# A change to a kernel

A Trainium2 kernel in raw Bass for eight cores. Each change is traced through the code before it is run; then its result is given, and at the end why.

## The inputs

From the reference program:

~~~python
D_MODEL = 1024
BATCH = 1
SEQ = 1024
DEPTH = 2
N_MIXERS = 2
N_FNET = (DEPTH + 1) // 2
N_RWKV = DEPTH // 2
FNET_GROUPS = 4
FNET_GROUP_DIM = D_MODEL // FNET_GROUPS
HEAD_DIM = 64
N_HEADS = D_MODEL // HEAD_DIM
N_DIR = 2
R_DECAY = max(32, int(round(1.8 * D_MODEL ** 0.5 / 32)) * 32)
R_AAA = max(32, int(round(1.8 * D_MODEL ** 0.5 / 32)) * 32)
R_GATE = max(32, int(round(0.6 * D_MODEL ** 0.8 / 32)) * 32)
D_FF = 256 * ((8 * D_MODEL // 3 + 255) // 256)
CONV_WIDTH = 3
RMS_EPS = 1e-6
GN_EPS = 64e-5
L2_EPS = 1e-12
kernel_name = 'hybrid_fnet_rwkv7_encoder'
_drawn_inputs = setup_inputs
def setup_inputs(seed: int = 0) -> dict:
    key = jax.random.key(seed)
    ks = iter(jax.random.split(key, 32))
    nrm = lambda shape, scale: jax.random.normal(next(ks), shape, jnp.float32) * scale
    uni = lambda shape, lo, hi: jax.random.uniform(next(ks), shape, jnp.float32, lo, hi)
    d = D_MODEL
    return {
        'x': nrm((BATCH, SEQ, d), 1.0),
        'norm_mix_g': 1.0 + nrm((DEPTH, d), 0.05),
        'norm_ffn_g': 1.0 + nrm((DEPTH, d), 0.05),
        'norm_final_g': 1.0 + nrm((d,), 0.05),
        'fnet_w_o': nrm((N_FNET, d, d), d ** -0.5),
        'fnet_b_o': nrm((N_FNET, d), 0.01),
        'rwkv_mu': uni((N_RWKV, 2, 6, d), 0.0, 0.5),
        'rwkv_w_rkv': nrm((N_RWKV, 3, d, d), d ** -0.5),
        'rwkv_w0': uni((N_RWKV, N_DIR, d), -6.0, -1.0),
        'rwkv_w1': nrm((N_RWKV, N_DIR, d, R_DECAY), d ** -0.5),
        'rwkv_w2': nrm((N_RWKV, N_DIR, R_DECAY, d), 0.1 * R_DECAY ** -0.5),
        'rwkv_a0': nrm((N_RWKV, N_DIR, d), 0.1),
        'rwkv_a1': nrm((N_RWKV, N_DIR, d, R_AAA), d ** -0.5),
        'rwkv_a2': nrm((N_RWKV, N_DIR, R_AAA, d), R_AAA ** -0.5),
        'rwkv_g1': nrm((N_RWKV, d, R_GATE), d ** -0.5),
        'rwkv_g2': nrm((N_RWKV, R_GATE, d), R_GATE ** -0.5),
        'rwkv_k_k': 0.85 + nrm((N_RWKV, d), 0.05),
        'rwkv_k_a': 1.0 + nrm((N_RWKV, d), 0.05),
        'rwkv_r_k': nrm((N_RWKV, N_HEADS, HEAD_DIM), 0.1),
        'rwkv_ln_w': 1.0 + nrm((N_RWKV, d), 0.05),
        'rwkv_ln_b': nrm((N_RWKV, d), 0.01),
        'rwkv_w_o': nrm((N_RWKV, d, d), d ** -0.5),
        'ffn_w_in': nrm((DEPTH, d, 2 * D_FF), d ** -0.5),
        'ffn_conv_w': nrm((DEPTH, CONV_WIDTH, 2 * D_FF), CONV_WIDTH ** -0.5),
        'ffn_conv_b': nrm((DEPTH, 2 * D_FF), 0.01),
        'ffn_w_out': nrm((DEPTH, D_FF, d), D_FF ** -0.5),
    }
def setup_inputs(seed=0):
    import zlib
    import numpy as np
    out = dict(_drawn_inputs(seed))
    spreads = {}
    factors = {'fnet_b_o': 4.031,
     'rwkv_w1': 8.0,
     'rwkv_w2': 8.0,
     'rwkv_a0': 3.952,
     'rwkv_ln_w': 2.882,
     'rwkv_ln_b': 21.933,
     'ffn_conv_b': 5.827}
    for name, (base, spread) in spreads.items():
        noise = np.random.default_rng([zlib.crc32(name.encode()), seed]).standard_normal(out[name].shape)
        drawn = base * np.exp(spread * noise) if base else spread * noise
        out[name] = jnp.asarray(drawn.astype(out[name].dtype))
    for name, factor in factors.items():
        out[name] = (out[name] * factor).astype(out[name].dtype)
    return out
~~~

## The kernel

This version passes the check below. Parts that the changes do not touch are left out, as marked.

~~~python
from contextlib import ExitStack
import numpy as np
import concourse.bass as bass
from concourse import mybir
F32 = mybir.dt.float32
F32R = mybir.dt.float32r
I32 = mybir.dt.int32
ALU = mybir.AluOpType
ACT = mybir.ActivationFunctionType
AX = mybir.AxisListType
P = 128
D = 1024
S = 1024
KT = D // P
HALF = 512
GROUPS = 4
# ... lines 17 to 22 left out
HD = 64
NZ = 2
CH = 64
NCH = S // CH
# ... lines 27 to 52 left out
    def sb(self, name, shape, dt=F32):
        return self.stack.enter_context(self.nc.sbuf_tensor(f"{self.stage}_{name}", shape, dt))
    def ps(self, name, shape, dt=F32):
# ... lines 56 to 58 left out
def after(eng, sem, count):
    if not (isinstance(count, int) and count <= 0):
        eng.wait_ge(sem, count)
# ... lines 62 to 68 left out
    for dst, src in ahead:
        sp.dma_start(dst, src).then_inc(done, 16)
    sp.wait_ge(done, 16 * len(ahead))
def identity(pool, idn, done, count):
    pool.memset(idn[:, :], 0.0).then_inc(done, 1)
    pool.wait_ge(done, count + 1)
    pool.affine_select(out=idn[:, :], in_=idn[:, :], compare_op=ALU.not_equal, fill=1.0, base=0, pattern=[[-1, P]],
                       channel_multiplier=1).then_inc(done, 1)
# ... lines 77 to 94 left out
def fnet(nc, sems, io, h, x_hi, x_lo, rstd, ahead):
# ... lines 96 to 107 left out
    te, to = ([h[:, 2 * u + i, :].rearrange("p (g d) -> p g d", g=GROUPS) for u in range(2)] for i in range(2))
# ... lines 109 to 116 left out
    with Buffers(nc, "fn", sems) as b:
# ... lines 118 to 140 left out
        ps = b.ps("ps", [P, 8, HALF])
# ... lines 142 to 156 left out
        with nc.Block() as block:
# ... lines 158 to 221 left out
            def _(act):
# ... lines 223 to 260 left out
                def spread(n):
                    u = n % 2
                    act.wait_ge(s["wf"], 2 * n + 2)
                    after(act, s["pe_n"], n - 1)
                    act.copy(w_hi[u], wf[u]).then_inc(s["w_hi"], 1)
# ... lines 266 to 418 left out
            def _(pe):
# ... lines 420 to 478 left out
                small = ps[:, 7, 0:2 * GROUPS].rearrange("p (g n) -> p g n", g=GROUPS)
# ... lines 480 to 483 left out
                small = ps[:, 7, 2 * GROUPS:2 * GROUPS + 2]
# ... lines 485 to 832 left out
def mix_project(nc, sems, old_sems, put_sems, io, scr, fetch, kall, h, rstd, w_hi, w_lo, w, gain, mu, pick, spare):
# ... lines 834 to 840 left out
    with Buffers(nc, "mp", sems) as b:
# ... lines 842 to 854 left out
        ps = b.ps("ps", [P, 8, HALF])
# ... lines 856 to 899 left out
        left, turns, stored = {}, {}, {}
# ... lines 901 to 1136 left out
OWN = CH * 2
BLOCKS = S // OWN
NPOS = NCH - OWN // CH
# ... lines 1140 to 1142 left out
def states(nc, sems, old_sems, put_sems, s_first, io, scr, fetch, keys, first, k_o, hn_o, wide_h, v_o, hid_o, r_o, g_o, early_tile, pc_o,
           edge):
    NB, LEN = CH // 16, NPOS * CH
    NTB = LEN // P
    BP = 2 * NB * NPOS
    HL, HH = slice(0, HD), slice(HD, P)
    half = (HL, HH)
    NPAIR = NPOS // 2
# ... lines 1151 to 1164 left out
    with Buffers(nc, "st", sems) as b:
# ... lines 1166 to 1169 left out
        kk, sq, inv, sg, ag, ep = (once[:, int(bounds[n]):int(bounds[n + 1])] for n in range(6))
# ... lines 1171 to 1195 left out
        LF, DI = ([early_tile[:, n * LEN:(n + 1) * LEN].rearrange("p (n t) -> p n t", t=CH), b.sb(f"{name}1", [P, NPOS, CH])]
# ... lines 1197 to 1202 left out
        M, Y2, Y0 = (mid_[:, n * LEN:(n + 1) * LEN].rearrange("p (n t) -> p n t", t=CH) for n in range(3))
        BT = b.sb("BT", [P, NPOS, HD])
        sub, tri, prod = (b.sb(n, [BP, 16, 16]) for n in ("sub", "tri", "prod"))
# ... lines 1206 to 1223 left out
        pm = b.ps("pm", [P, 2, 8, CH])
# ... lines 1225 to 1280 left out
        MEM_FIRST, MEM_DONE = 7, 33
# ... lines 1282 to 1319 left out
        with nc.Block() as block:
            @block.sync
            def _(sp):
# ... lines 1323 to 1329 left out
                def load_receptance(n):
# ... lines 1331 to 1334 left out
                    for tile_, dst, k, c in pieces(n):
                        src = io["w_rkv"][0, k.start * P:k.stop * P, tile_ * P + c.start:tile_ * P + c.stop]
                        sp.dma_start(dst, src.rearrange("(k p) n -> p k n", p=P)).then_inc(s_w0[tile_], 16)
                def send_blocks(t):
                    q = t % 2
                    sp.wait_ge(s["gd"], taken["L", t, 1][1])
                    for hh in range(2):
                        for k in range(NB):
                            p0 = HD * hh + 16 * k
# ... lines 1344 to 1349 left out
                def return_blocks(t):
# ... lines 1351 to 1356 left out
                    for hh in range(2):
                        for k in range(NB):
                            p0 = HD * hh + 16 * k
# ... lines 1360 to 1390 left out
            def _(pool):
                done = [0]
                def ordered(make):
                    after(pool, s["mem"], done[0])
                    make().then_inc(s["mem"], 1)
                    done[0] += 1
# ... lines 1397 to 1401 left out
                ordered(lambda: pool.affine_select(out=idn[:, :], in_=idn[:, :], compare_op=ALU.not_equal, fill=1.0, base=0,
                                                   pattern=[[-1, P]], channel_multiplier=1))
# ... lines 1404 to 1411 left out
                ordered(lambda: pool.affine_select(out=tri[:, :, :], in_=tri[:, :, :], compare_op=ALU.not_equal, fill=1.0,
                                                   base=0, pattern=[[-1, 16], [1, 16]], channel_multiplier=0))
                for hh in range(2):
                    eye = one[half[hh], hh, :]
                    ordered(lambda eye=eye: pool.affine_select(out=eye, in_=eye, compare_op=ALU.not_equal, fill=1.0, base=0,
                                                               pattern=[[-1, HD]], channel_multiplier=1))
                    up, lw = upper[half[hh], :], lower[half[hh], :]
                    of = off[half[hh], :].rearrange("p (a b) -> p a b", b=16)
                    ordered(lambda up=up: pool.affine_select(out=up, in_=up, compare_op=ALU.is_ge, fill=0.0, base=-1,
                                                             pattern=[[1, CH]], channel_multiplier=-1))
                    ordered(lambda lw=lw: pool.affine_select(out=lw, in_=lw, compare_op=ALU.is_ge, fill=0.0, base=-1,
                                                             pattern=[[-1, CH]], channel_multiplier=1))
                    ordered(lambda of=of: pool.affine_select(out=of, in_=of, compare_op=ALU.is_ge, fill=0.0, base=-1,
                                                             pattern=[[16, NB], [0, 16]], channel_multiplier=-1))
# ... lines 1426 to 1430 left out
                ordered(lambda: pool.affine_select(out=flip[:, :], in_=flip[:, :], compare_op=ALU.not_equal, fill=1.0, base=1 - P,
                                                   pattern=[[1, P]], channel_multiplier=1))
# ... lines 1433 to 1446 left out
                def values(t):
# ... lines 1448 to 1452 left out
                    src = scr["vrow"][0:LEN, t * P:(t + 1) * P].rearrange("(n s) (h i) -> s n h i", s=CH, h=2)
# ... lines 1454 to 1490 left out
            def _(act):
# ... lines 1492 to 1564 left out
                def own_keys():
                    act.wait_ge(s_own_key, 16 * EDGE)
                    tail = kg[:, EDGE - 1, :].rearrange("p (k t) -> p k t", t=CH)
                    for dst, k0, k1 in ((k_o, 0, KT), (hid_o, KT, KT + 2)):
                        for c, src in edges(kg, 1, k0, k1):
                            act.copy(dst[:, :, c], src).then_inc(s["own"], 1)
                        act.copy(dst[:, :, WIN - 1:WIN], tail[:, k0:k1, CH - 1:CH]).then_inc(s["own"], 1)
                def body(i, early, mid, late, linked):
                    t = i + 2
                    def steps(*places):
                        for n in places if linked else ():
                            carry(i - 1, n)
                            if i == KT and n == 12:
                                act.wait_ge(s["gate"], 1)
                                for dst, src in taken_out(g_o, g_bank):
                                    act.copy(dst, src).then_inc(s["end"], 1)
                    if i == -1:
                        act.wait_ge(s["mem"], MEM_DONE)
# ... lines 1583 to 1609 left out
                    if early:
                        act.wait_ge(s["dve"], V_N * t + V_NORM)
                        after(act, s["dve"], V_N * (t - 1) + V_K)
                        act.copy(inv[:, :].rearrange("p (k h d) -> p k h d", h=2, d=HD),
                                 norm[:, :, :].unsqueeze(3).to_broadcast([P, NTB, 2, HD])).then_inc(s["act"], 1)
# ... lines 1615 to 1658 left out
            def _(dve):
# ... lines 1660 to 1671 left out
                dve.wait_ge(s["mem"], MEM_FIRST)
# ... lines 1673 to 1677 left out
                def take(kind, t, g):
                    at = place[kind, t, g]
                    dve.wait_ge(s["gram"], at + 1)
                    src = pg[:, at % 2, 0:NPAIR, :]
                    if kind == "L":
                        after(dve, s["merge"], M_N * (t - 2) + m_place["M", 1] + 1)
                        dve.tensor_tensor(pairs(LF[t % 2][:, :, :])[:, :, g, :], src,
                                          upper[:, :].unsqueeze(1).to_broadcast([P, NPAIR, CH]), ALU.mult).then_inc(s["gd"], 1)
                    else:
                        after(dve, s["merge"], M_N * t)
                        dve.tensor_tensor(slots(AR)[:, :, 1 + g, :], src,
                                          lower[:, :].unsqueeze(1).to_broadcast([P, NPAIR, CH]), ALU.mult).then_inc(s["gd"], 1)
                def substitute(t, rows):
                    if 1 in rows:
                        dve.wait_ge(s["rd"], 16 * t + 16)
                        after(dve, s["iw"], 16 * t)
                    for r in rows:
                        after(dve, s["sub"], 30 * t + 2 * (r - 1))
                        dve.tensor_tensor(prod[:, 0:r, 0:r], tri[:, 0:r, 0:r].rearrange("p s j -> p j s"),
                                          sub[:, 0:r, r:r + 1].rearrange("p s o -> p o s").to_broadcast([BP, r, r]),
                                          ALU.mult).then_inc(s["sub"], 1)
                        dve.wait_ge(s["sub"], 30 * t + 2 * r - 1)
                        dve.tensor_reduce(tri[:, r, 0:r], prod[:, 0:r, 0:r], AX.X, ALU.add).then_inc(s["sub"], 1)
                    if 15 in rows:
                        dve.wait_ge(s["sub"], 30 * t + 30)
                        dve.sem_inc(s["inv"], 1)
                def add(kind, dst, i, g):
                    at = m_place[kind, g]
                    dve.wait_ge(s["merge"], M_N * i + at + 1)
                    dve.tensor_tensor(dst[:, UNITS[g], :], pm[:, at % 2, 0:size(UNITS[g]), :], Y0[:, UNITS[g], :],
                                      ALU.add).then_inc(s["md"], 1)
                def operator(i, n):
                    g, odd = n // 2, n % 2
                    at = m_place["O", n]
                    dve.wait_ge(s["merge"], M_N * i + at + 1)
                    after(dve, s["link"], NPOS * (i - 1))
                    shape = [P, size(PAIRED[g]), 2, HD]
                    dve.tensor_tensor(ops[i % 2][:, odd::2, :, :][:, PAIRED[g]], pairs(pm[:, at % 2, 0:size(UNITS[g]), :]),
                                      one[:, :, :].unsqueeze(1).to_broadcast(shape), ALU.add).then_inc(s["md"], 1)
# ... lines 1717 to 1755 left out
                def own_inputs():
# ... lines 1757 to 1761 left out
                    for c, src in edges(hg, 2, 0, KT):
                        dve.tensor_copy(wide_h[:, :, c], src).then_inc(s["wide"], 1)
# ... lines 1764 to 1799 left out
                def own_bk(z, some=range(4)):
# ... lines 1801 to 1803 left out
                    dve.wait_ge(s["merge"], M_N * (KT - 1))
                    for n in some:
                        f, src, hh = 2 + n // 2, (ag_o[z], sg_o[z])[n // 2], n % 2
# ... lines 1807 to 1822 left out
                def own_edges():
# ... lines 1824 to 1829 left out
                    dve.wait_ge(s["we"], NZ)
# ... lines 1831 to 1849 left out
                def body(i, early, mid, late, linked):
# ... lines 1851 to 1854 left out
                    if i == -1:
                        dve.wait_ge(s["mem"], MEM_DONE)
# ... lines 1857 to 1904 left out
            def _(pe):
                pe.wait_ge(s["mem"], MEM_FIRST)
# ... lines 1907 to 1918 left out
                def within(kind, t, g):
# ... lines 1920 to 1933 left out
                    mm.then_inc(s["gram"], 1)
                def merge(t, *kinds):
                    lf, di, x = LF[t % 2], DI[t % 2], abk[t % 2]
                    factors = {"M": (lf, di), "Y0": (di, BT), "Y1": (M, Y0), "Y2": (M, Y1), "Y3": (M, Y2)}
                    needs = {"M": (), "Y0": (), "Y1": ("M", "Y0"), "Y2": ("Y1",), "Y3": ("Y2",), "O": ("Y3",)}
                    for at, (kind, g) in enumerate(merges):
                        if kind not in kinds:
                            continue
                        gg = g // 2 if kind == "O" else g
                        sem, value = m_taken[merges[at - 2]]
                        after(pe, s[sem], per_tile[sem] * (t if at >= 2 else t - 1) + value if at >= 2 or t else 0)
                        for need in needs[kind]:
                            sem, value = m_taken[need, gg]
                            pe.wait_ge(s[sem], per_tile[sem] * t + value)
                        if kind == "M":
                            pe.wait_ge(s["f"], t + 1)
                            pe.wait_ge(s["ir"], 128 * t + 128)
                        if kind == "Y0":
                            pe.wait_ge(s["ga"], taken["B", t, 1][1])
                        if kind == "O":
                            pe.wait_ge(s["gd"], taken["R", t, 1][1])
                        for n in range(size(UNITS[gg])):
                            j = UNITS[gg].start + n
                            if kind == "O":
                                h = half[g % 2]
                                for a in range(2):
                                    pe.matmul(pm[half[a], at % 2, n, :], AR[h, j, a, :], Y3[h, j, :], start=n == 0, stop=False)
                                continue
                            for h in half:
                                mm = pe.matmul(pm[h, at % 2, n, :], factors[kind][0][h, j, :], factors[kind][1][h, j, :],
                                               start=True, stop=True)
                        for j in range(UNITS[gg].start, UNITS[gg].stop) if kind == "O" else ():
                            hh, c = j % 2, j - j % 2 + g % 2
                            mm = pe.matmul(pm[half[1 - hh], at % 2, j - UNITS[gg].start, :], x[:, 2, c, :], one[:, hh, :], start=False,
                                           stop=j + 2 >= UNITS[gg].stop)
                        mm.then_inc(s["merge"], 1)
# ... lines 1970 to 1986 left out
                def own_hidden():
                    pe.wait_ge(s["v"], 3)
                    pe.wait_ge(s["mem"], MEM_DONE)
# ... lines 1990 to 2011 left out
                def own_norm():
                    pe.wait_ge(s["mem"], MEM_DONE)
# ... lines 2014 to 2054 left out
                def body(i, early, mid, late, linked):
                    t = i + 2
                    left = iter(range(NPOS))
# ... lines 2058 to 2151 left out
def own_output(nc, sems, io, y_o, before, last, edge, bonus, g_o, h_o, h2, n2, ahead):
    (ask, step_in, br, kv) = edge
    HL, HH = slice(0, HD), slice(HD, P)
    with Buffers(nc, "oo", sems) as b:
# ... lines 2156 to 2166 left out
        pm = b.ps("pm", [P, KT, 256])
# ... lines 2168 to 2185 left out
        with nc.Block() as block:
# ... lines 2187 to 2230 left out
            def _(act):
# ... lines 2232 to 2235 left out
                act.activation(sd[:, :, :], pm[:, :, 0:WIN], ACT.Sqrt, bias=eps[:, 0:1]).then_inc(s_a, 1)
# ... lines 2237 to 2275 left out
def own_feed_forward(nc, sems, io, out, out_stored, h2, n2, w, wo, c, gain):
    RW = FF_RING
    in_view = io["ffn_in"][1].rearrange("(k p) n -> p k n", p=P)
    with Buffers(nc, "of", sems) as b:
# ... lines 2280 to 2304 left out
        with nc.Block() as block:
# ... lines 2306 to 2319 left out
            def _(pool):
# ... lines 2321 to 2323 left out
                pool.affine_select(out=idn[:, :], in_=idn[:, :], compare_op=ALU.not_equal, fill=1.0, base=0,
                                   pattern=[[-1, P]], channel_multiplier=1).then_inc(s_mem, 1)
# ... lines 2326 to 2357 left out
            def _(act):
                def spread(i):
                    after(act, s_wo[i % RW], 16 * (i // RW))
                    after(act, s_dn, i - 1)
                    act.copy(wo_hi[i % 2][:, :, :], wo[i % RW][:, :, :]).then_inc(s_whi, 1)
# ... lines 2363 to 2419 left out
                    f = slice(hf * HALF, (hf + 1) * HALF)
                    dve.scalar_tensor_tensor(y[:, f], dn[:, hf, :], stat[:, 2:3], gain[:, f], ALU.mult, ALU.mult).then_inc(s_n, 1)
                dve.wait_ge(s_n, 3)
                dve.sem_inc(s_n, 1)
def recurrence(nc, sems, old_sems, s_first, scr, pc, first, St, spare, G, BK, ask, y_o, before):
    NP = NZ * KT
    NCH = OWN // CH
    NB = CH // 16
    G, BK = ([t[:, n] for n in range(OWN // CH)] for t in (G, BK))
    with Buffers(nc, "wkv", sems) as b:
        SV = [b.sb(f"SV{i}", [P, NP, 2, HD]) for i in range(2)]
# ... lines 2431 to 2445 stand in the diff
        off = b.sb("off", [P, CH])
        pg = b.ps("pg", [P, 2, 4, P])
        pm = b.ps("pm", [P, 2, 8, CH])
        pq = b.ps("pq", [P, 2, 8, CH])
# ... lines 2450 to 2464 stand in the diff
                def load(n, q):
                    after(sp, s["pe_x"], 2 * n - 2)
                    after(sp, s["pe_y"], 2 * n - 2)
                    after(sp, s["pe_s"], 2 * n - 2)
                    after(sp, s["tr"], 4 * n - 4)
                    for hh in range(2):
# ... lines 2471 to 2504 stand in the diff
                def ordered(make):
                    after(pool, s["mem"], done[0])
                    make().then_inc(s["mem"], 1)
                    done[0] += 1
                ordered(lambda: pool.memset(mask[:, :, :], 1.0))
                for hh in range(2):
                    for f in range(2):
                        mk = mask[HD * hh:HD * hh + HD, f, :]
                        ordered(lambda mk=mk, f=f: pool.affine_select(
                            out=mk, in_=mk, compare_op=ALU.is_ge, fill=0.0, base=f - 1, pattern=[[1, CH]],
                            channel_multiplier=-1))
# ... lines 2516 to 2532 stand in the diff
                        ordered(lambda hh=hh, q=q: pool.memset(LR[q][other[hh], :, 1 + hh, :], 0.0))
                pool.wait_ge(s["mem"], MEM_DONE)
                for n in range(NCH):
                    q = n % 2
                    pool.wait_ge(s[f"vt{q}"], 64 * (n // 2) + 64)
                    for hh in range(2):
                        after(pool, s["vc"], 2 * n + hh)
                        pool.tensor_copy(UV[q][other[hh], :, hh, :], SV[q][other[hh], :, hh, :]).then_inc(s["vc"], 1)
                pool.wait_ge(s["vc"], 2 * NCH)
                for n in range(NCH):
                    pool.wait_ge(s["tri"], 16 * n + 16)
                    after(pool, s["f"], n)
                    after(pool, s["pe_m"], 2 * n)
                    pool.tensor_tensor(F[:, :, :], LR[n % 2][:, :, 0, :], off[:, :].unsqueeze(1).to_broadcast([P, NP, CH]),
# ... lines 2547 to 2549 left out
            def _(pe):
                def gram(n, q):
                    for u in range(4):
                        bank = pairs_of_banks[u % 2]
                        after(pe, s["tri"], 16 * n + 4 * u - 4)
                        for k in range(4):
                            for hh in range(2):
                                mm = pe.matmul(bank[hh][:, k * P:(k + 1) * P], BK[q][half[hh], 4 * u + k, :, :],
                                               G[q][half[hh], 4 * u + k, hh, :, :], start=True, stop=True)
                                if k == 3:
                                    mm.then_inc(s["gram"], 1)
                def turn(n, q):
                    for u, bank in enumerate((py, pm)):
                        after(pe, s["bt"], 4 * n + 2 * u - 2)
                        for k in range(8):
                            for hh in range(2):
                                mm = pe.transpose(bank[:, hh, k, :],
                                                  BK[q][half[hh], 8 * u + k, :, :].rearrange("p f t -> p (f t)"),
                                                  idn[half[hh], half[hh]])
                                if k == 7:
                                    mm.then_inc(s["tr"], 1)
                def small(out, lhs, rhs):
                    for k in range(8):
                        for hh in range(2):
# ... lines 2574 to 2584 stand in the diff
                    after(pe, s["sv"], 4 * n)
                    pe.wait_ge(s["in"], 3)
                    for g in range(2):
                        after(pe, s["sum"], 2 * n + g - 1)
                        for k in range(8):
                            for hh in range(2):
                                j = 8 * g + k
# ... lines 2592 to 2606 stand in the diff
                            for hh in range(2):
                                j = 8 * g + k
                                mm = pe.matmul(pq[half[hh], g, k, :], BT[q][:, j, hh, :], UV[q][:, j, hh, :],
                                               start=True, stop=True)
                        mm.then_inc(s["pe_s"], 1)
                    for g in range(2):
                        after(pe, s["y"], 2 * n + g - 1)
                        pe.wait_ge(s["bt"], 4 * NCH)
                        for k in range(8):
                            j = 8 * g + k
                            for hh in range(2):
                                pe.matmul(py[half[hh], g, k, :], SV[q][:, j, hh, :], G[q][:, j, hh, 1, :], start=True,
                                          stop=False)
                            for hh in range(2):
                                mm = pe.matmul(py[half[hh], g, k, :], UV[q][:, j, hh, :], LR[q][:, j, 1 + hh, :],
                                               start=False, stop=True)
                        mm.then_inc(s["pe_y"], 1)
                for n in range(NCH):
                    gram(n, n % 2)
                    pe.wait_ge(s["mem"], MEM_IDN)
                    turn(n, n % 2)
                pe.wait_ge(s["tri"], 16 * NCH)
                pe.wait_ge(s_first, 16 * NZ)
                for j in range(NP):
                    for h in half:
                        mm = pe.matmul(pg[h, 0, 0, j:j + 1], first[h, j, :], ask[h, j // KT, j % KT:j % KT + 1], start=True,
# ... lines 2633 to 2640 stand in the diff
                def turned(n, q):
                    for g in range(4):
                        hh, j0 = g % 2, 8 * (g // 2)
                        act.wait_ge(s["tr"], 4 * n + g + 1)
                        after(act, s["pe_s"], 2 * n - 2)
                        act.copy(BT[q][:, j0:j0 + 8, hh, :], (py, pm)[g // 2][:, hh, :, :]).then_inc(s["bt"], 1)
                def merged(n):
# ... lines 2648 to 2655 stand in the diff
                        act.wait_ge(s["pe_x"], 2 * n + g + 1)
                        act.copy(X[:, gs, :], pq[:, g, :, :]).then_inc(s["x"], 1)
# ... lines 2658 to 2665 stand in the diff
                        after(act, s["pe_y"], 2 * n)
                        for hh in range(2):
                            act.copy(SV[1 - q][half[hh], gs, hh, :], St[half[hh], gs, :]).then_inc(s["sv"], 1)
                    for g in range(2):
                        gs = slice(8 * g, 8 * g + 8)
                        act.wait_ge(s["pe_y"], 2 * n + g + 1)
                        act.copy(y_o[:, n, gs, :], py[:, g, :, :]).then_inc(s["y"], 1)
                act.wait_ge(s_first, 16 * NZ)
                for hh in range(2):
# ... lines 2675 to 2684 stand in the diff
                def triangles(n, q, some):
                    for g in some:
                        hh, j0 = g % 2, 4 * (g // 2)
                        dve.wait_ge(s["gram"], 8 * n + g + 1)
                        bank = pairs_of_banks[g // 2 % 2][hh]
                        for part, dst in ((other[hh], G[q][other[hh], j0:j0 + 4, hh, :, :]),
                                          (half[hh], LR[q][half[hh], j0:j0 + 4, 0:2 + hh:1 + hh, :])):
                            mk = mask[part, :, :].unsqueeze(1).to_broadcast([HD, 4, 2, CH])
# ... lines 2693 to 2716 stand in the diff
                        after(dve, s["st"], 2 * n + g - 1)
                        dve.tensor_tensor(sum_[:, gs, :], pq[:, g, :, :], St[:, gs, :], ALU.add).then_inc(s["sum"], 1)
                        dve.wait_ge(s["sum"], 2 * n + g + 1)
                        after(dve, s["sv"], 4 * n)
                        decay = pc[:, bass.ds(n, 1), gs].rearrange("p c j -> p (c j)").unsqueeze(2).to_broadcast([P, 8, HD])
                        dve.tensor_tensor(St[:, gs, :], sum_[:, gs, :], decay, ALU.mult).then_inc(s["st"], 1)
                dve.wait_ge(s["mem"], MEM_MASK)
# ... lines 2724 to 2738 stand in the diff
    "fnet_gain": (P, D), "fnet_fold": (D, D), "fnet_nyq": (P, D), "fnet_b": (P, KT),
    "mix_gain": (P, KT), "ffn_gain": (2, P, KT), "final_gain": (P, D),
    "mu": (6, P, KT, 2), "w_rkv": (3, D, D), "w1": (D, NZ * RANK), "w2": (NZ * RANK, D),
    "a1": (D, NZ * RANK), "a2": (NZ * RANK, D), "g1": (D, RG), "g2": (RG, D), "vec": (P, 7, KT), "bias": (P, D),
    "ln": (P, 2, KT), "w_o": (D, D), "ffn_in": (2, D, 2 * DFF), "ffn_out": (2, DFF, D), "ffn_conv": (2, P, 2 * FT, 4),
    "turned": (P, S), "dirs": (P, NPOS * CH), "rows": (P, NPOS * CH), "go_on": (P, NPOS), "pick": (P, BLOCKS),
    "place": (P, 2 * S // P), "gather": (P, G_VALUE + 1), "inside": (P, WIN),
}
WHOLE = ("turned", "place", "gather")
def program(nc, io, out):
    scr = {n: nc.dram_tensor(f"scr_{n}", list(shape), F32, kind="Internal").ap() for n, shape in {
# ... lines 2750 to 2757 stand in the diff
    with ExitStack() as shared:
        out_stored = shared.enter_context(nc.semaphore("out_stored"))
        everywhere = shared.enter_context(nc.sbuf_tensor("everywhere", [P, KT * S + S], F32))
        fetch = shared.enter_context(nc.sbuf_tensor("fetch", [P, G_VALUE + 1], I32))
        h = everywhere[:, 0:KT * S].rearrange("p (k t) -> p k t", k=KT)
        rstd = everywhere[:, KT * S:]
        kall = everywhere[:, 0:NPOS * LINE].rearrange("p (n k t) -> p n k t", k=KT + 2, t=CH)
        first_sems, mix_sems, put_sems, states_sems, later_sems = (Semaphores(nc) for _ in range(5))
        def act_pair(b, name, shape):
            return b.sb(name + "_hi", shape, F32R), b.sb(name + "_lo", shape, F32R)
        with Buffers(nc, "l0", first_sems) as top:
# ... lines 2769 to 2780 left out
            feed_forward(nc, first_sems, "f0", h, rstd, ff_gain, x_hi, x_lo, ff_w, io["ffn_in"][0], io["ffn_out"][0], taps,
                         scr["h"].rearrange("(c p) (k t) -> c p k t", p=P, t=CH), ahead, io["w_rkv"][1],
                         [mix_w[:, 0, :], mix_w[:, 1, :]] + [t[:, :, :].rearrange("p k n -> p (k n)") for t in ff_w])
            mix_project(nc, mix_sems, first_sems, put_sems, io, scr, fetch, kall, h, rstd, x_hi, x_lo, mix_w, mix_gain, mu, pick, ff_w)
        first_sems.free()
        with Buffers(nc, "l1", later_sems) as top:
            first = top.sb("first", [P, NZ * KT, HD])
            k_o = top.sb("k_o", [P, KT, WIN])
            widths = [KT * (WIN + 2), KT * WIN, KT * (WIN + 2), KT * WIN, KT * WIN, 2 * WIN]
            spare = top.sb("own", [P, sum(widths)])
# ... lines 2791 to 2795 left out
            pc = top.sb("pc", [P, OWN // CH, NZ * KT])
            edge = [top.sb(n, [P, NZ, KT] + more) for n, more in (("ask", []), ("step", [2]), ("br", []), ("kv", []))]
            early_tile = top.sb("early", [P, 5 * NPOS * CH])
            s_first = put_sems.make("st_s_first")
            states(nc, states_sems, mix_sems, put_sems, s_first, io, scr, fetch, everywhere, first, k_o, hn_o, wide_h, v_o, hid_o, r_o, g_o,
# ... lines 2801 to 2807 left out
            recurrence(nc, later_sems, states_sems, s_first, scr, pc, first, last, spare[:, widths[0] + widths[1]:], G, BK, edge[0], y_o, before)
# ... lines 2809 to 2859 left out
    for z, on in enumerate((ahead, ~ahead)):
# ... lines 2861 to 2888 left out
def layout(x, norm_mix_g, norm_ffn_g, norm_final_g, fnet_w_o, fnet_b_o, rwkv_mu, rwkv_w_rkv, rwkv_w0, rwkv_w1,
# ... lines 2890 to 2894 left out
    half, last = by_group[:, 0:P], np.zeros((P, D), np.float32)
# ... lines 2896 to 2921 left out
def kernel(**inputs):
# ... lines 2923 to 2933 left out
    for name, shape in INPUTS.items():
        assert maps[0][name].shape == shape, (name, maps[0][name].shape, shape)
        io[name] = nc.dram_tensor(name, list(shape), I32 if name in WHOLE else F32, kind="ExternalInput").ap()
# ... lines 2937 to 2940 left out
~~~

## The check

Each version is built for the chip and then run in the instruction-level simulator with its race detector on. The run must end, and the outputs must be finite and agree with the reference within bounds. A version can fail by a data race, a semaphore race, a deadlock, NaN or inf, wrong values, a read of memory that it has not written, or a refusal by the build. The simulator fills memory that was never written with NaN and refuses most reads of bytes that still belong to an earlier tile.

## Change 1, to the kernel above

~~~diff
--- before.py
+++ after.py
@@ -2431,15 +2431,15 @@
         UV = [b.sb(f"UV{i}", [P, NP, 2, HD]) for i in range(2)]
         LR = [b.sb(f"LR{i}", [P, NP, 3, CH]) for i in range(2)]
         BT = [b.sb(f"BT{i}", [P, NP, 2, HD]) for i in range(2)]
-        sub = b.sb("sub", [P, 16, 16])
-        inv = b.sb("inv", [P, 16, 16])
+        sub = [b.sb(f"sub{i}", [P, 16, 16]) for i in range(2)]
+        inv = b.sb("inv", [P, 2, 16, 16])
         prod = b.sb("prod", [P, 16, 16])
-        DI = b.sb("DI", [P, NP, CH])
+        DI, DIt = ([b.sb(f"{n}{i}", [P, NP, CH]) for i in range(2)] for n in ("DI", "DIt"))
         F = b.sb("F", [P, NP, CH])
-        M = b.sb("M", [P, NP, CH])
-        DIt = b.sb("DIt", [P, NP, CH])
-        invt = b.sb("invt", [P, 16, 16])
-        U1, U2, U3 = (b.sb(f"U{i}", [P, NP, HD]) for i in range(3))
+        M = (b.sb("M", [P, NP, CH]), DI[0])
+        invt = sub
+        U1, U2 = (b.sb(f"U{i}", [P, NP, HD]) for i in range(2))
+        U3 = U1
         X, sum_ = (spare[:, i * NP * HD:(i + 1) * NP * HD].rearrange("p (j t) -> p j t", t=HD) for i in range(2))
         idn = b.sb("idn", [P, P])
         mask = b.sb("mask", [P, 2, CH])
@@ -2450,15 +2450,21 @@
         py = b.ps("py", [P, 2, 8, CH])
         pairs_of_banks = ([pg[:, n, :, :].rearrange("p k c -> p (k c)") for n in range(2)],
                           [pq[:, n, :, :].rearrange("p k c -> p (k c)") for n in range(2)])
-        names = ("mem", "in", "vt0", "vt1", "gram", "tri", "tr", "bt", "wr", "rd", "sub", "inv", "iw", "ir", "f", "pe_m", "m",
-                 "pe_x", "x", "pe_u1", "u1", "pe_u2", "u2", "pe_u3", "u3", "pe_u", "u", "vc", "pe_s", "sum", "st", "sv", "pe_y",
+        names = ("mem", "in", "vt0", "vt1", "gram", "tri", "tr", "bt", "wr0", "wr1", "rd0", "rd1", "sub", "inv", "iw0",
+                 "iw1", "ir0", "ir1", "irt0", "irt1", "f", "pe_m", "m", "uv", "pe_x", "x", "pe_u1", "u1", "pe_u2", "u2", "pe_u3", "u3", "pe_u", "u", "vc", "pe_s", "sum", "st", "sv", "pe_y",
                  "y", "ask", "before")
         s = {n: b.sem(f"s_{n}") for n in names}
-        MEM_MASK, MEM_IDN, MEM_DONE = 5, 7, 18
+        MEM_MASK, MEM_IDN, MEM_INV, MEM_DONE = 5, 7, 10, 21
         HL = slice(0, HD)
         HH = slice(HD, P)
         half = (HL, HH)
         other = (HH, HL)
+        def send_half(eng, n, hh):
+            eng.wait_ge(s["tri"], 16 * n + 16)
+            for k in range(NB):
+                p0 = HD * hh + 16 * k
+                eng.dma_start(scr["blocks"][n, hh, k].rearrange("j s t -> s j t"),
+                              LR[n][p0:p0 + 16, :, 0, 16 * k:16 * k + 16]).then_inc(s[f"wr{n}"], 16)
         with nc.Block() as block:
             @block.sync
             def _(sp):
@@ -2471,34 +2477,34 @@
                         for z, rows in enumerate((scr["vrow"][NPOS * CH:S, :], scr["own_vt"])):
                             vsrc = rows[n * CH:(n + 1) * CH, :].rearrange("s (t h i) -> s t h i", t=KT, h=2)
                             sp.dma_start(SV[q][other[hh], z * KT:(z + 1) * KT, hh, :], vsrc[:, :, hh, :]).then_inc(s[f"vt{q}"], 16)
-                def exchange(n, q):
+                def take_in(n):
+                    sp.wait_ge(s[f"wr{n}"], 128)
+                    sp.dma_start(sub[n][:, :, :].rearrange("p s t -> p (s t)"),
+                                 scr["blocks"][n].rearrange("h k j s t -> (h k j) (s t)")).then_inc(s[f"rd{n}"], 16)
+                def put_back(n):
+                    sp.wait_ge(s["inv"], n + 1)
+                    for name, t in (("inverse", inv[:, n, :, :]), ("inverse_t", invt[n][:, :, :])):
+                        sp.dma_start(scr[name][n].rearrange("h k j s t -> (h k j) (s t)"),
+                                     t.rearrange("p s t -> p (s t)")).then_inc(s[f"iw{n}"], 16)
+                def spread(n, dst, name, landed):
+                    sp.wait_ge(s[f"iw{n}"], 32)
                     for hh in range(2):
-                        sp.wait_ge(s["tri"], 16 * n + 16)
                         for k in range(NB):
                             p0 = HD * hh + 16 * k
-                            sp.dma_start(scr["blocks"][hh, k].rearrange("j s t -> s j t"),
-                                         LR[q][p0:p0 + 16, :, 0, 16 * k:16 * k + 16]).then_inc(s["wr"], 16)
-                    sp.wait_ge(s["wr"], 128 * n + 128)
-                    after(sp, s["inv"], n)
-                    sp.dma_start(sub[:, :, :].rearrange("p s t -> p (s t)"),
-                                 scr["blocks"].rearrange("h k j s t -> (h k j) (s t)")).then_inc(s["rd"], 16)
-                    sp.wait_ge(s["inv"], n + 1)
-                    sp.dma_start(scr["inverse"].rearrange("h k j s t -> (h k j) (s t)"),
-                                 inv[:, :, :].rearrange("p s t -> p (s t)")).then_inc(s["iw"], 16)
-                    sp.dma_start(scr["inverse_t"].rearrange("h k j s t -> (h k j) (s t)"),
-                                 invt[:, :, :].rearrange("p s t -> p (s t)")).then_inc(s["iw"], 16)
-                    sp.wait_ge(s["iw"], 32 * n + 32)
-                    after(sp, s["pe_u"], 2 * n)
-                    for dst, src in ((DI, "inverse"), (DIt, "inverse_t")):
-                        for hh in range(2):
-                            for k in range(NB):
-                                p0 = HD * hh + 16 * k
-                                sp.dma_start(dst[p0:p0 + 16, :, 16 * k:16 * k + 16],
-                                             scr[src][hh, k].rearrange("j s t -> s j t")).then_inc(s["ir"], 16)
+                            sp.dma_start(dst[n][p0:p0 + 16, :, 16 * k:16 * k + 16],
+                                         scr[name][n, hh, k].rearrange("j s t -> s j t")).then_inc(s[f"{landed}{n}"], 16)
                 for n in range(NCH):
                     load(n, n % 2)
                 for n in range(NCH):
-                    exchange(n, n % 2)
+                    send_half(sp, n, 0)
+                    take_in(n)
+                sp.wait_ge(s["mem"], MEM_DONE)
+                put_back(0)
+                spread(0, DI, "inverse", "ir")
+                put_back(1)
+                spread(0, DIt, "inverse_t", "irt")
+                spread(1, DI, "inverse", "ir")
+                spread(1, DIt, "inverse_t", "irt")
             @block.gpsimd
             def _(pool):
                 done = [0]
@@ -2516,17 +2522,18 @@
                 ordered(lambda: pool.memset(idn[:, :], 0.0))
                 ordered(lambda: pool.affine_select(out=idn[:, :], in_=idn[:, :], compare_op=ALU.not_equal, fill=1.0,
                                                    base=0, pattern=[[-1, P]], channel_multiplier=1))
-                ordered(lambda: pool.memset(inv[:, :, :], 0.0))
-                ordered(lambda: pool.affine_select(out=inv[:, :, :], in_=inv[:, :, :], compare_op=ALU.not_equal,
-                                                   fill=1.0, base=0, pattern=[[-1, 16], [1, 16]],
-                                                   channel_multiplier=0))
+                ordered(lambda: pool.memset(inv[:, :, :, :], 0.0))
+                for n in range(2):
+                    ordered(lambda n=n: pool.affine_select(out=inv[:, n, :, :], in_=inv[:, n, :, :], compare_op=ALU.not_equal,
+                                                           fill=1.0, base=0, pattern=[[-1, 16], [1, 16]],
+                                                           channel_multiplier=0))
                 ordered(lambda: pool.memset(off[:, :], 1.0))
                 for hh in range(2):
                     mk = off[HD * hh:HD * hh + HD, :].rearrange("p (a b) -> p a b", b=16)
                     ordered(lambda mk=mk: pool.affine_select(
                         out=mk, in_=mk, compare_op=ALU.is_ge, fill=0.0, base=-1, pattern=[[16, NB], [0, 16]],
                         channel_multiplier=-1))
-                for t in (DI, DIt):
+                for t in (*DI, *DIt):
                     ordered(lambda t=t: pool.memset(t[:, :, :], 0.0))
                 for hh in range(2):
                     for q in range(2):
@@ -2574,11 +2581,12 @@
                             mm = pe.matmul(out(half[hh], k), lhs(half[hh], k), rhs(half[hh], k), start=True, stop=True)
                     return mm
                 def merge(n):
-                    pe.wait_ge(s["ir"], 256 * n + 256)
+                    pe.wait_ge(s[f"ir{n}"], 128)
                     pe.wait_ge(s["f"], n + 1)
                     pe.wait_ge(s["bt"], 4 * NCH)
+                    after(pe, s["u3"], 2 * n)
                     for g in range(2):
-                        small(lambda h, k: pm[h, g, k, :], lambda h, k: DI[h, 8 * g + k, :],
+                        small(lambda h, k: pm[h, g, k, :], lambda h, k: DI[n][h, 8 * g + k, :],
                               lambda h, k: F[h, 8 * g + k, :]).then_inc(s["pe_m"], 1)
                 def advance(n, q, landed):
                     pe.wait_ge(s[f"vt{q}"], landed)
@@ -2592,15 +2600,20 @@
                                 mm = pe.matmul(pq[half[hh], g, k, :], G[q][:, j, hh, 0, :], SV[q][:, j, hh, :],
                                                start=True, stop=True)
                         mm.then_inc(s["pe_x"], 1)
-                    for out, ps, left, right, need in (("pe_u1", pm, M, X, "x"), ("pe_u2", pq, M, U1, "u1"),
-                                                       ("pe_u3", pm, M, U2, "u2"), ("pe_u", pq, DIt, U3, "u3")):
+                    for out, ps, left, right, need in (("pe_u1", pm, M[n], X, "x"), ("pe_u2", pq, M[n], U1, "u1"),
+                                                       ("pe_u3", pm, M[n], U2, "u2"), ("pe_u", pq, DIt[n], U3, "u3")):
+                        if out == "pe_u":
+                            pe.wait_ge(s[f"irt{n}"], 128)
                         for g in range(2):
                             pe.wait_ge(s["m"], 2 * n + 2)
                             pe.wait_ge(s[need], 2 * n + g + 1)
                             small(lambda h, k: ps[h, g, k, :], lambda h, k: left[h, 8 * g + k, :],
                                   lambda h, k: right[h, 8 * g + k, :]).then_inc(s[out], 1)
+                    if n + 1 < NCH:
+                        merge(n + 1)
                     for g in range(2):
-                        pe.wait_ge(s["u"], 4 * n + 2 * g + 2)
+                        pe.wait_ge(s["u"], 2 * n + g + 1)
+                        pe.wait_ge(s["uv"], 2 * n + g + 1)
                         pe.wait_ge(s["vc"], 2 * n + 2)
                         pe.wait_ge(s["bt"], 4 * NCH)
                         for k in range(8):
@@ -2633,8 +2646,8 @@
                                        stop=True)
                 mm.then_inc(s["ask"], 1)
                 pe.wait_ge(s["mem"], MEM_DONE)
+                merge(0)
                 for n in range(NCH):
-                    merge(n)
                     advance(n, n % 2, 64 * (n // 2 + 1))
             @block.scalar
             def _(act):
@@ -2648,8 +2661,7 @@
                     for g in range(2):
                         gs = slice(8 * g, 8 * g + 8)
                         act.wait_ge(s["pe_m"], 2 * n + g + 1)
-                        after(act, s["pe_u"], 2 * n)
-                        act.copy(M[:, gs, :], pm[:, g, :, :]).then_inc(s["m"], 1)
+                        act.copy(M[n][:, gs, :], pm[:, g, :, :]).then_inc(s["m"], 1)
                 def advanced(n, q):
                     for g in range(2):
                         gs = slice(8 * g, 8 * g + 8)
@@ -2658,8 +2670,9 @@
                     for g in range(2):
                         gs = slice(8 * g, 8 * g + 8)
                         act.wait_ge(s["pe_u"], 2 * n + g + 1)
-                        for hh in range(2):
-                            act.copy(UV[q][half[hh], gs, hh, :], pq[half[hh], g, :, :]).then_inc(s["u"], 1)
+                        act.copy(UV[q][HL, gs, 0, :], pq[HL, g, :, :]).then_inc(s["u"], 1)
+                    if n + 1 < NCH:
+                        merged(n + 1)
                     for g in range(2):
                         gs = slice(8 * g, 8 * g + 8)
                         act.wait_ge(s["st"], 2 * n + g + 1)
@@ -2675,10 +2688,11 @@
                     act.copy(SV[0][half[hh], :, hh, :], first[half[hh], :, :]).then_inc(s["in"], 1)
                 for n in range(NCH):
                     turned(n, n % 2)
+                    send_half(act, n, 1)
                 act.wait_ge(s["ask"], 1)
                 act.copy(before[:, :, :].rearrange("p z k -> p (z k)"), pg[:, 0, 0, 0:NP]).then_inc(s["before"], 1)
+                merged(0)
                 for n in range(NCH):
-                    merged(n)
                     advanced(n, n % 2)
             @block.vector
             def _(dve):
@@ -2693,24 +2707,27 @@
                             dve.tensor_tensor(dst, bank[part, :].rearrange("p (j f t) -> p j f t", f=2, t=CH), mk,
                                               ALU.mult).then_inc(s["tri"], 1)
                 def substitute(n):
-                    dve.wait_ge(s["rd"], 16 * n + 16)
-                    after(dve, s["iw"], 32 * n)
+                    dve.wait_ge(s[f"rd{n}"], 16)
                     for t in range(1, 16):
                         after(dve, s["sub"], 30 * n + 2 * (t - 1))
-                        dve.tensor_tensor(prod[:, 0:t, 0:t], inv[:, 0:t, 0:t].rearrange("p s j -> p j s"),
-                                          sub[:, 0:t, t:t + 1].rearrange("p s o -> p o s").to_broadcast([P, t, t]),
+                        dve.tensor_tensor(prod[:, 0:t, 0:t], inv[:, n, 0:t, 0:t].rearrange("p s j -> p j s"),
+                                          sub[n][:, 0:t, t:t + 1].rearrange("p s o -> p o s").to_broadcast([P, t, t]),
                                           ALU.mult).then_inc(s["sub"], 1)
                         dve.wait_ge(s["sub"], 30 * n + 2 * t - 1)
-                        dve.tensor_reduce(inv[:, t, 0:t], prod[:, 0:t, 0:t], AX.X, ALU.add).then_inc(s["sub"], 1)
+                        dve.tensor_reduce(inv[:, n, t, 0:t], prod[:, 0:t, 0:t], AX.X, ALU.add).then_inc(s["sub"], 1)
                     dve.wait_ge(s["sub"], 30 * n + 30)
-                    dve.tensor_copy(invt[:, :, :], inv[:, :, :].rearrange("p t j -> p j t")).then_inc(s["inv"], 1)
+                    dve.tensor_copy(invt[n][:, :, :], inv[:, n, :, :].rearrange("p t j -> p j t")).then_inc(s["inv"], 1)
                 def solved(n):
                     for ready, ps, done, dst in (("pe_u1", pm, "u1", U1), ("pe_u2", pq, "u2", U2), ("pe_u3", pm, "u3", U3)):
                         for g in range(2):
                             gs = slice(8 * g, 8 * g + 8)
                             dve.wait_ge(s[ready], 2 * n + g + 1)
                             dve.tensor_tensor(dst[:, gs, :], ps[:, g, :, :], X[:, gs, :], ALU.add).then_inc(s[done], 1)
-                def advanced(n):
+                def advanced(n, q):
+                    for g in range(2):
+                        gs = slice(8 * g, 8 * g + 8)
+                        dve.wait_ge(s["pe_u"], 2 * n + g + 1)
+                        dve.tensor_copy(UV[q][HH, gs, 1, :], pq[HH, g, :, :]).then_inc(s["uv"], 1)
                     for g in range(2):
                         gs = slice(8 * g, 8 * g + 8)
                         dve.wait_ge(s["pe_s"], 2 * n + g + 1)
@@ -2724,15 +2741,14 @@
                 triangles(0, 0, range(8))
                 dve.wait_ge(s_first, 16 * NZ)
                 dve.tensor_copy(St[:, :, :], first[:, :, :]).then_inc(s["in"], 1)
-                triangles(1, 1, range(4))
-                dve.wait_ge(s["mem"], MEM_DONE)
+                triangles(1, 1, range(8))
+                dve.wait_ge(s["mem"], MEM_INV)
                 substitute(0)
-                triangles(1, 1, range(4, 8))
                 substitute(1)
                 dve.wait_ge(s["in"], 3)
                 for n in range(NCH):
                     solved(n)
-                    advanced(n)
+                    advanced(n, n % 2)
 INPUTS = {
     "x_tok": (S, D), "x_mirror": (FOLD, D), "x_feat": (D, S), "alt": (1, FOLD + 2),
     "cos_tok": (FOLD, FOLD + 2), "sin_tok": (FOLD, FOLD), "grp": (P, 6 * P), "nyq": (HD, 5 * P),
@@ -2750,8 +2766,8 @@
         "h": (NCH * P, KT * CH), "own_rstd": (P, WIN + 2), "key": (NCH * P, LINE), "vt": (2 * S, HALF),
         "snaps": ((SNAPS + 1) * P, KT * CH), "parts": (2, CH // 16, NPOS, 16, 16), "solved": (2, CH // 16, NPOS, 16, 16),
         "own_vt": (OWN, D),
-        "blocks": (2, CH // 16, NZ * KT, 16, 16), "inverse": (2, CH // 16, NZ * KT, 16, 16),
-        "inverse_t": (2, CH // 16, NZ * KT, 16, 16)}.items()}
+        "blocks": (2, 2, CH // 16, NZ * KT, 16, 16), "inverse": (2, 2, CH // 16, NZ * KT, 16, 16),
+        "inverse_t": (2, 2, CH // 16, NZ * KT, 16, 16)}.items()}
     scr["vrow"] = scr["vt"].rearrange("(s b) n -> s (b n)", b=2)
     scr["keys"] = scr["key"].rearrange("(c p) (k t) -> c p k t", p=P, t=CH)
     scr["snap"] = scr["snaps"].rearrange("(b p) (k t) -> b p k t", p=P, t=CH)
~~~

### Trace

1. Inventory, in diff order.
 - Buffers: `sub` becomes two tiles, `inv` gains an index of 2, and `DI`/`DIt` become pairs. `M` is now (own tile, `DI[0]`), `invt = sub`, and `U3 = U1`.
 - Names: `wr`, `rd`, `iw` and `ir` are split per n, and `irt0`, `irt1` and `uv` are new. `MEM_INV` is 10 and `MEM_DONE` is 21. `send_half` is new.
 - Sync: `exchange` becomes `send_half`, `take_in`, `put_back` and `spread`.
 - Pool: one more `affine_select` on `inv`, and four `DI`/`DIt` memsets.
 - PE: `merge(0)` is hoisted and `merge(1)` moves inside `advance(0)`. There are new waits on `u3`, `irt` and `uv`.
 - Act: it sends the second half of the blocks, copies only the low `UV` half, and runs `merged(1)` inside `advanced(0)`.
 - DVE: `triangles(1, 1, range(8))` comes before `substitute(0)`, and the high `UV` half is copied there.
 - DRAM: `blocks`, `inverse` and `inverse_t` gain a leading 2.

2. Do the memory counts fit? Mask takes 1+4 = 5 and idn makes 7. The `inv` memset plus two selects make 10, which is `MEM_INV`. Off takes 1+2, giving 13, and the four memsets over `(*DI, *DIt)` give 17. The old total of 18 left 4 after its 14, so the `LR` zeroing takes 4 and the new total is 21. Both constants agree. DVE starting at 10 touches only `inv`, `sub` and `prod`, all finished or unrelated by then.

3. Block exchange, n=0. Sync and Act each wait `tri` 16 and issue NB = 4 DMAs from `LR[0]` into `scr["blocks"][0, hh, k]`. The two queues add 8·16 = 128, and `take_in` waits `wr0` for 128. Can a partial set meet that wait? No: 128 is the sum of every increment that `wr0` ever gets, so all have landed. For n=1 the threshold is `tri` 32, with semaphore `wr1`. `blocks[n]` flattens to 2·4·16 = 128 rows by 256, which matches `sub[n]`. The `LR` zeroing by Pool covers slots 1 and 2 on other partitions, while the DMA reads slot 0.

4. Can Act's new waits deadlock? Act runs `turned(0)`, waits `tri` 16, runs `turned(1)`, then waits `tri` 32. PE's `gram(1)` waits `tri` 12, 16, 20 and 24, and needs nothing from Act. `turn(1)` needs `bt` 2 and 4, given by `turned(0)`, which precedes Act's first `tri` wait. DVE reaches `tri` 32 from `gram` 16, `s_first` and `mem` 5 alone. Sync runs all of `load` first, whose waits are counts at or below 0. No cycle appears.

5. Solve. `substitute(0)` waits `rd0` 16, and `substitute(1)` waits `rd1` 16 and then `sub` 30. Each multiply waits for the previous reduce and each reduce for its multiply, so same-engine reads of `prod` and `inv` are semaphore-ordered. Does `invt[n]` overwrite `sub[n]` while it is read? The copy waits `sub` 30n+30, so every multiply of `sub[n]` has completed. `put_back(0)` waits `inv` 1 and reads `inv[:, 0]` and `invt[0]`. `substitute(1)` writes only index 1.

6. `put_back` adds 32 on `iw{n}`, and `spread` waits 32. Each `spread` issues 8 DMAs for 128 on `ir{n}` or `irt{n}`. `merge(n)` waits `ir{n}` 128, and the final multiply waits `irt{n}` 128 before reading `DIt[n]`. The zero background of all four tiles comes before the DMA writes, through sync's `MEM_DONE` wait. DRAM reads follow the `iw` wait, so the DMA read-after-write hazard is covered by a full count.

7. Is `M[1]` = `DI[0]` safe? It is written by `act.copy(M[n]...)` after `pe_m` reaches 3, then 4. `DI[0]` is read only by `merge(0)`, whose increments are `pe_m` 1 and 2, and matmuls complete in program order. The DMA into `DI[0]` was waited by PE through `ir0`. `spread(1, DI)` targets `DI[1]`. `M[0]` stays untouched while iteration 0 uses it, so dropping the `pe_u` wait costs nothing.

8. Is `U3 = U1` safe? `pe_u2` reads U1. DVE writes it again only after waiting `pe_u2` 2n+2 in the U2 pass, and then `pe_u3`. `pe_u` reads U3. DVE's next U1 write, for n=1, comes after waiting `pe_u` 2 in `advanced(0)`. Both groups are covered.

9. PSUM `pm`. It is two banks, one per g. The chain is:
 - `merge(0)` follows `bt` 8, so the transposes have been copied out.
 - `pe_u1` waits `m` 2.
 - `pe_u3` follows the wait on `u1` 2 made for `pe_u2`.
 - `merge(1)` waits `u3` 2, so DVE has read both banks.
 - `advance(1)` waits `m` 4 before overwriting.
 `F` for n=1 needs `tri` 32 and `pe_m` 2, and PE waits `f` 2.

10. PSUM `pq`. After `pe_u`, Act reads HL of bank g and DVE reads HH of the same bank, possibly in the same cycle. Is that a collision? The Trainium skill's "PSUM — Partial Sum Buffer" puts collisions at bank × 32-partition quadrant, and says different quadrants of one bank ran clean. Partitions 0–63 and 64–127 share no quadrant. `pe_s` then overwrites bank g after `u` 2n+g+1 and `uv` 2n+g+1, with one increment per g on each. The old two-per-g count is replaced consistently.

11. Is `UV[q]` complete? Act writes HL slot 0 and DVE writes HH slot 1. Pool writes HH slot 0 and HL slot 1, covered by `vc` 2n+2. That is full coverage, and q differs per n, so nothing is reused.

12. New order inside iteration 0. Act does `u`, then `merged(1)`, then waits `st`. PE does `pe_u`, `merge(1)`, then `pe_s`. `merge(1)` needs `ir1`, `f` 2 and `u3` 2. Sync reaches `ir1` without any PE wait, since its `pe_u` wait is gone. Pool's `F` needs `vc` 4, reached from `vt0` and `vt1`. DVE gives `uv` before waiting `pe_s`. No circular wait. X for n=1 is overwritten only after Act saw `pe_u` 2, which follows `u3` 2.

13. Operands and space. `inv[:, n, t, 0:t]` is a [P, t] output for a [P, t, t] reduce, which is legal. The DVE copy reads PSUM and writes fp32 SBUF on the same partitions. Growth is +1 (`sub`) +1 (`inv`) +8 (`DI`/`DIt`) −1 (`invt`) −4 (U3) = +5 KiB per partition. The tiles left out prevent a total. Seven more semaphores are taken, and the pool's remaining count is also not printed.

14. Weighing. No unordered access and no wrong index was found. The riskiest new access is Act writing `M[1]` over `DI[0]`, closed by `act.wait_ge(s["pe_m"], 2 * n + g + 1)`. Next is the split read of `pq`, closed by disjoint quadrants. What remains is unseen space and semaphore totals. The forecast is a pass.

Verdict before the run: it passes the check (chance of passing: 85 in 100).

### Result

The version passed the check. It also gave the right result on a Trainium2 chip.

## Why change 1 passed

A near version failed with a semaphore race:

~~~text
SemaphoreRace: PE (I-15273) waits for semaphore $115 wkv_s_irt >= 128, which can be met by SP (I-14741) (incremented it to 16), SP (I-14742) (incremented it to 32), SP (I-14743) (incremented it to 48), SP (I-14744) (incremented it to 64), SP (I-14745) (incremented it to 80), SP (I-14746) (incremented it to 96), SP (I-14747) (incremented it to 112), SP (I-14748) (incremented it to 128) and also by SP (I-14759) (incremented it to 144), SP (I-14760) (incremented it to 160), SP (I-14761) (incremented it to 176), SP (I-14762) (incremented it to 192), SP (I-14763) (incremented it to 208), SP (I-14764) (incremented it to 224), SP (I-14765) (incremented it to 240), SP (I-14766) (incremented it to 25 [cut]
~~~

From that version to this one:

~~~diff
--- before.py
+++ after.py
@@ -2451,6 +2451,6 @@
         pairs_of_banks = ([pg[:, n, :, :].rearrange("p k c -> p (k c)") for n in range(2)],
                           [pq[:, n, :, :].rearrange("p k c -> p (k c)") for n in range(2)])
-        names = ("mem", "in", "vt0", "vt1", "gram", "tri", "tr", "bt", "wr0", "wr1", "rd", "sub", "inv", "iw", "ir", "irt", "f", "pe_m", "m",
-                 "uv", "pe_x", "x", "pe_u1", "u1", "pe_u2", "u2", "pe_u3", "u3", "pe_u", "u", "vc", "pe_s", "sum", "st", "sv", "pe_y",
+        names = ("mem", "in", "vt0", "vt1", "gram", "tri", "tr", "bt", "wr0", "wr1", "rd0", "rd1", "sub", "inv", "iw0",
+                 "iw1", "ir0", "ir1", "irt0", "irt1", "f", "pe_m", "m", "uv", "pe_x", "x", "pe_u1", "u1", "pe_u2", "u2", "pe_u3", "u3", "pe_u", "u", "vc", "pe_s", "sum", "st", "sv", "pe_y",
                  "y", "ask", "before")
         s = {n: b.sem(f"s_{n}") for n in names}
@@ -2481,17 +2481,17 @@
                     sp.wait_ge(s[f"wr{n}"], 128)
                     sp.dma_start(sub[n][:, :, :].rearrange("p s t -> p (s t)"),
-                                 scr["blocks"][n].rearrange("h k j s t -> (h k j) (s t)")).then_inc(s["rd"], 16)
+                                 scr["blocks"][n].rearrange("h k j s t -> (h k j) (s t)")).then_inc(s[f"rd{n}"], 16)
                 def put_back(n):
                     sp.wait_ge(s["inv"], n + 1)
                     for name, t in (("inverse", inv[:, n, :, :]), ("inverse_t", invt[n][:, :, :])):
                         sp.dma_start(scr[name][n].rearrange("h k j s t -> (h k j) (s t)"),
-                                     t.rearrange("p s t -> p (s t)")).then_inc(s["iw"], 16)
+                                     t.rearrange("p s t -> p (s t)")).then_inc(s[f"iw{n}"], 16)
                 def spread(n, dst, name, landed):
-                    sp.wait_ge(s["iw"], 32 * n + 32)
+                    sp.wait_ge(s[f"iw{n}"], 32)
                     for hh in range(2):
                         for k in range(NB):
                             p0 = HD * hh + 16 * k
                             sp.dma_start(dst[n][p0:p0 + 16, :, 16 * k:16 * k + 16],
-                                         scr[name][n, hh, k].rearrange("j s t -> s j t")).then_inc(s[landed], 16)
+                                         scr[name][n, hh, k].rearrange("j s t -> s j t")).then_inc(s[f"{landed}{n}"], 16)
                 for n in range(NCH):
                     load(n, n % 2)
@@ -2582,5 +2582,5 @@
                     return mm
                 def merge(n):
-                    pe.wait_ge(s["ir"], 128 * n + 128)
+                    pe.wait_ge(s[f"ir{n}"], 128)
                     pe.wait_ge(s["f"], n + 1)
                     pe.wait_ge(s["bt"], 4 * NCH)
@@ -2604,5 +2604,5 @@
                                                        ("pe_u3", pm, M[n], U2, "u2"), ("pe_u", pq, DIt[n], U3, "u3")):
                         if out == "pe_u":
-                            pe.wait_ge(s["irt"], 128 * n + 128)
+                            pe.wait_ge(s[f"irt{n}"], 128)
                         for g in range(2):
                             pe.wait_ge(s["m"], 2 * n + 2)
@@ -2708,5 +2708,5 @@
                                               ALU.mult).then_inc(s["tri"], 1)
                 def substitute(n):
-                    dve.wait_ge(s["rd"], 16 * n + 16)
+                    dve.wait_ge(s[f"rd{n}"], 16)
                     for t in range(1, 16):
                         after(dve, s["sub"], 30 * n + 2 * (t - 1))
~~~

The easiest place to break was the completion wait for blocks landing in `DIt[n]`. `spread(0, DIt, "inverse_t", "irt")` and `spread(1, DIt, "inverse_t", "irt")` each issue 8 DMAs, adding 128. Nothing makes sync wait for PE between them. Here `.then_inc(s[f"{landed}{n}"], 16)` and `pe.wait_ge(s[f"irt{n}"], 128)` give each n its own semaphore, whose full total is 128, so no other increment can meet the wait.

The near version kept one `irt` and waited `128 * n + 128`. Its message names exactly that: PE waits for `wkv_s_irt >= 128`, which can be met by the first 8 increments (16 to 128) and also by later ones from 144 up. Those belong to the second `spread`, possibly in flight with the first. The rule comes from the message and from the Trainium skill's DMA page: one semaphore per in-flight slot, because engine completions of a later DMA can fill an earlier count.

The first kernel shared `ir` and `rd` safely, since `after(sp, s["pe_u"], 2 * n)` and, for `rd`, `sp.wait_ge(s["inv"], n + 1)` in the previous `exchange` held sync until the consumer had passed its wait. The `pe_u` line is gone, and the `inv` wait, now in `put_back`, comes after both `take_in` calls. The message names only `irt`.

The trace in hindsight. The forecast was right. Step 3 decided the matter for the block exchange: 128 is every increment `wr0` ever gets. Step 6 gave the right counts for `ir{n}` and `irt{n}`, "8 DMAs for 128", but never said that the split by n is what makes the `irt` waits sound once the `pe_u` wait is removed. Step 5 passed over the split into `rd0` and `rd1`. Step 13 left space and semaphore totals open because lines are left out, and step 14 carried that doubt. The accepted build settles both. The chip's right result agrees with the quadrant reading of `pq` in step 10.

To carry over. When a change lets DMAs of a later round be issued before the consumer has passed its wait for the earlier round, and without waiting for the earlier round's own increments, check that each round counts on its own semaphore, and look for the removed wait that used to hold the issuer back.
